# A change to a kernel

A Trainium2 kernel in raw Bass. Each change is traced through the code before it is run; then its result is given, and at the end why.

## The inputs

From the reference program:

~~~python
D_MODEL = 1024
BATCH = 1
SEQ = 256
DEPTH = 4
CHUNK = 64
QBLOCK = 128
ROPE_THETA = 10000.0
NORM_EPS = 1e-6
N_MIXERS = 3
A_HEADS = 8
A_QK_DIM = 64
A_V_DIM = 2 * A_QK_DIM
A_WIDTH = A_HEADS * A_V_DIM
A_QK_WIDTH = A_HEADS * 2 * A_QK_DIM
A_IN = 2 * A_QK_WIDTH + A_WIDTH + A_WIDTH
B_WIDTH = D_MODEL
B_CONV = 31
B_IN = 3 * B_WIDTH
C_HEADS = 8
C_NOPE = 128
C_ROPE = 64
C_QK = C_NOPE + C_ROPE
C_V = 128
C_Q_LORA = 256
C_KV_LORA = 128
C_WIDTH = C_HEADS * C_V
C_IN = C_Q_LORA + C_KV_LORA + C_ROPE + C_WIDTH
N_A = (DEPTH + 2) // 3
N_B = (DEPTH + 1) // 3
N_C = DEPTH // 3
DEPTH_2 = 2
N_EVEN = (DEPTH_2 + 1) // 2
N_ODD = DEPTH_2 // 2
N_Q_HEADS = 8
N_KV_HEADS = 2
HEAD_DIM = 64
Q_GROUP = N_Q_HEADS // N_KV_HEADS
WINDOW = 128
ATTN_BLOCK = 128
ALIBI_MAX = 8.0
CONV_WIDTH_B = D_MODEL // 2
CONV_GROUPS_B = 8
CONV_K_B = 3
Q_DIM = N_Q_HEADS * HEAD_DIM
KV_DIM = N_KV_HEADS * HEAD_DIM
EVEN_IN = Q_DIM + 2 * KV_DIM + 3 * CONV_WIDTH_B
EVEN_MIX = Q_DIM + CONV_WIDTH_B
def setup_inputs(seed=0):
    out = dict(first_inputs(seed))
    for name, value in second_inputs(seed + 1).items():
        if name != "x":
            out[name + "_2"] = value
    return out
def setup_inputs(seed=0):
    import zlib
    import numpy as np
    out = dict(_drawn_inputs(seed))
    spreads = {}
    factors = {'a_norm_g': 3.728,
     'a_q_norm_g': 4.632,
     'a_k_norm_g': 5.767,
     'a_sub_norm_g': 5.764,
     'b_norm_g': 5.924,
     'b_b_in': 8.0,
     'b_conv_b': 8.0,
     'b_ln_g': 8.0,
     'b_ln_b': 8.0,
     'c_norm_g': 5.523,
     'c_cq_norm_g': 8.0,
     'c_ckv_norm_g': 8.0,
     'c_q_norm_g': 8.0,
     'c_k_norm_g': 7.915,
     'norm_mix_2': 3.826,
     'norm_ffn_2': 21.504,
     'hy_q_gain_2': 64.0,
     'hy_k_gain_2': 64.0,
     'hy_sinks_2': 43.152,
     'rg_conv_b_2': 30.162,
     'rg_gate_a_b_2': 64.0,
     'rg_gate_x_b_2': 64.0}
    for name, (base, spread) in spreads.items():
        noise = np.random.default_rng([zlib.crc32(name.encode()), seed]).standard_normal(out[name].shape)
        drawn = base * np.exp(spread * noise) if base else spread * noise
        out[name] = __import__('jax').numpy.asarray(drawn.astype(out[name].dtype))
    for name, factor in factors.items():
        out[name] = (out[name] * factor).astype(out[name].dtype)
    return out
~~~

## The kernel

This version passes the check below. Parts that the changes do not touch are left out, as marked.

~~~python
from contextlib import ExitStack
import numpy as np
import concourse.bass as bass
from concourse import mybir
ALU = mybir.AluOpType
ACT = mybir.ActivationFunctionType
F32 = mybir.dt.float32
F32R = mybir.dt.float32r
I32 = mybir.dt.int32
U32 = mybir.dt.uint32
AX = mybir.AxisListType.X
P = 128
SEQ = 256
TILES = SEQ // P
D = 1024
KC = D // P
EPS = 1e-6
MASKED = -1e30
A_HEADS, A_QK, A_V = 8, 64, 128
A_LAMBDA_INIT = (0.8 - 0.6 * float(np.exp(-0.3 * 0)), 0.8 - 0.6 * float(np.exp(-0.3 * 3)))
CHUNK = 64
CONV_TAPS = 31
C_HEADS, C_NOPE, C_ROPE, C_V = 8, 128, 64, 128
# ... lines 24 to 26 left out
H_HEADS, H_KV_HEADS, H_DIM = 8, 2, 64
# ... lines 28 to 35 left out
FF_STEPS = D_FF // FF_STEP
N_EXPERTS = 8
GRANULE = 2048
RAW = 6
SPLIT = 3
ITEMS = 16
# ... lines 42 to 53 left out
N_ROWS = 64
assert _row <= N_ROWS
SPREAD = {}
# ... lines 57 to 65 left out
def columns(inputs):
    rows = np.zeros((N_ROWS, D), np.float32)
# ... lines 68 to 72 left out
def constants(inputs):
    half = A_QK // 2
# ... lines 75 to 81 left out
    parts = {
# ... lines 83 to 93 left out
    at, col = {}, 0
    for name, a in parts.items():
        at[name] = (col, a.shape[1])
        col += a.shape[1]
    return np.ascontiguousarray(np.concatenate(list(parts.values()), axis=1).astype(np.float32)), at
class Banks:
    SHORT, LONG = 0, 4
    def __init__(self):
        self.turns = {0: 0, 4: 0}
        self.at = {}
        self.order = {}
        self.in_parts = {}
        self.ticks = {}
    def plan(self, name, ring=0, parts=False):
        n = self.turns[ring]
        self.turns[ring] += 1
        self.at[name] = (ring + n % 4, n // 4)
        self.order[name] = len(self.order)
        if parts:
            self.in_parts[name] = len(self.in_parts)
    def again(self, name, before):
        bank, use = self.at[before]
        self.at[name] = (bank, use + 1)
class Steps:
    def __init__(self, eng, sem):
        self.eng, self.sem, self.done = eng, sem, 0
    def link(self, instruction):
        self.done = self.done + 1
        instruction.then_inc(self.sem, 1)
        self.eng.wait_ge(self.sem, self.done)
A_FIRST = (0, 1, 2, 3, 6, 7)
A_BESIDE = (4, 5)
A_UNITS = A_FIRST + A_BESIDE
def a_order():
    order = []
    for n, u in enumerate(A_FIRST):
        order += [("product", 2 * u), ("product", 2 * u + 1)]
        before = A_FIRST[n - 1]
# ... lines 132 to 142 left out
def a_attention_order():
    order = []
    for s in range(ITEMS + 6):
# ... lines 146 to 154 left out
        if s >= 8 and (s - 8) % GROUP == 0:
            order.append(("output", g))
    return order
def piece_name(layer, piece):
    kind, u, half, t = piece
# ... lines 160 to 173 stand in the diff
    return [
        ("low", 0), ("low", 1), gate(0, 0, 0), gate(0, 0, 1), ("lowturn", 0), ("lowturn", 1), gate(0, 1, 0),
# ... lines 176 to 212 left out
    order = []
# ... lines 214 to 226 left out
    order = []
# ... lines 228 to 240 left out
    first, last = [("gates", h) for h in range(4)], [("gates", h) for h in range(4, R_HEADS)]
    return [("x", 0), ("x", 1), ("x", 2)] + first + [("x", 3), ("y", 0)] + last + [("y", 1), ("y", 2), ("y", 3)]
def ffn_order():
    order = []
# ... lines 245 to 254 left out
    order = [one for one in order if one not in early]
    at = order.index(("down", FF_STEPS - 2, 1))
    return order[:at] + early + order[at:]
def moe_order():
    last = FF_STEPS - 1
    order = []
# ... lines 261 to 282 left out
MOE_SHORT = sum(kind != "index" and kind not in DOWN for kind, _ in moe_order())
assert MOE_SHORT % 4 == 0
def plan_banks():
# ... lines 286 to 292 stand in the diff
                banks.ticks[(layer, i)] = len(banks.order)
            elif kind == "piece":
                if i[2] == 0:
                    banks.plan(piece_name(layer, i), Banks.LONG)
# ... lines 297 to 304 left out
        for kind, i in h_order() + h_attention_order():
# ... lines 306 to 326 left out
        for kind, i in c_order() + c_attention_order():
# ... lines 328 to 348 left out
        for kind, i in order:
            banks.plan((layer, kind, i), Banks.LONG if kind == "turn" else Banks.SHORT)
    norm(0)
    in_order("a0", a_order())
    a_attention("a0")
    norm(1)
    for kind, i in b_order():
# ... lines 356 to 361 stand in the diff
    norm(3)
    in_order("a1", a_order())
    a_attention("a1")
    norm(4)
    h_all("h")
    norm(5)
    for kind, j, t in ffn_order():
# ... lines 369 to 372 left out
    for kind, i in r_order():
# ... lines 374 to 385 left out
    for kind, j in moe_order():
        if kind != "index" and kind not in DOWN:
            banks.plan(("moe", kind, j), parts=kind in ("gather", "turn"))
    for half in range(2):
        banks.plan(("moe", "expert", half), Banks.LONG)
    for i in range(2):
        banks.plan(("moe", "scatter", i), Banks.LONG)
    for i in range(2):
        banks.again(("moe", "scatter", 2 + i), ("moe", "expert", i))
# ... lines 395 to 403 stand in the diff
def plan_granules(w, banks):
    granules, first = [], {}
    halves = 0
    def rows(a, c0, c1, col, n):
        return packed(a[P * c0:P * c1, col:col + n])
# ... lines 409 to 413 left out
    def in_piece(a, layer, kind, u, half, col):
# ... lines 415 to 417 left out
        last = (layer, kind, 2 * u + 1) if half == 1 else halves
        granules.append(Granule(rows(a, 4 * half, 4 * half + 4, col, 512), (4, 512), last, banks.ticks[(layer, kind, u, half)] - 1))
# ... lines 420 to 427 stand in the diff
    for layer in ("a0", "b", "c", "a1", "h", "ffn", "r"):
        first[layer] = len(granules)
        if layer[0] == "a":
            j = int(layer[1])
            for u in A_FIRST:
                halved(w["a_w_in"][j], 512 * u, 512, [(layer, "product", 2 * u), (layer, "product", 2 * u + 1)])
            for u in A_BESIDE:
                in_pieces(w["a_w_in"][j], layer, "product", u)
            for n in range(2):
# ... lines 437 to 444 stand in the diff
            for half in range(2):
                in_piece(a, layer, "gate", 0, half, C_HEAD_IN)
            whole(w["c_w_uq"][0], 0, 4 * C_QK, (layer, "q", 3))
            whole(w["c_w_ukv"][0], 0, C_HEADS * (C_NOPE + C_V), (layer, "kv", 7))
# ... lines 449 to 453 left out
        if layer == "h":
            a = w["hy_w_in_2"][0]
            col = {"gate": 768, "shift": 1280, "value": 1792}
# ... lines 457 to 470 left out
        if layer == "ffn":
            for kind, j, t in ffn_order():
                if kind in ("gate", "up") and t == 0:
                    halved(w[f"ffn_w_{kind}_2"][0], FF_STEP * j, FF_STEP, [(layer, kind, j, 0), (layer, kind, j, 1)])
                if kind == "down":
                    half = t
                    row = FF_STEP * j + 2 * P * half
                    src = packed(w["ffn_w_down_2"][0][row:row + 2 * P, :])
                    if j == FF_STEPS - 1 and half == 1:
                        granules.append(Granule(src, (2, D), (layer, "out", 3), banks.order[(layer, "out", 3)]))
                    else:
                        halves += 1
                        before = ("up", j + 1, 1) if j + half < FF_STEPS - 1 else ("turn", FF_STEPS - 1, 1)
                        granules.append(Granule(src, (2, D), halves, banks.order[(layer,) + before]))
        if layer == "r":
# ... lines 486 to 494 left out
            for half in range(2):
                for n in range(2):
                    last = (layer, "out", 2 * n + 1) if half == 1 else halves + 1
                    halves += half == 0
                    granules.append(Granule(rows(a, 4 * half, 4 * half + 4, 512 * n, 512), (4, 512), last, step + n * half))
# ... lines 500 to 505 stand in the diff
    def __init__(self, high, low):
        self.high, self.low = high, low
    def __getitem__(self, index):
        return Parts(self.high[index], self.low[index])
    def rearrange(self, pattern, **sizes):
        return Parts(self.high.rearrange(pattern, **sizes), self.low.rearrange(pattern, **sizes))
class Buffers:
    pass
class Core:
    def __init__(self, nc, ctx, w, consts, const_at, out, banks, plan):
        self.nc, self.w, self.consts, self.out = nc, w, consts, out
        self.banks = banks
        self.granules, self.first_granule, self.halves = plan
        self.engine_steps = {}
        self.split_so_far = {"act": 0, "dve": 0}
        def sb(name, shape, dtype=F32):
            return ctx.enter_context(nc.sbuf_tensor(name, shape, dtype))
        def sem(name):
            return ctx.enter_context(nc.semaphore(name))
        self.psum = ctx.enter_context(nc.psum_tensor("psum", [P, 8, 512], F32))
        self.raw = sb("raw", [P, RAW, GRANULE])
        self.high = sb("high", [P, SPLIT, GRANULE], F32R)
        self.low = sb("low", [P, SPLIT, GRANULE], F32R)
        self.x = sb("x", [P, TILES, D])
        self.h = sb("h", [P, TILES, D])
        self.hT = Parts(sb("hT_high", [P, KC, SEQ], F32R), sb("hT_low", [P, KC, SEQ], F32R))
# ... lines 532 to 534 left out
        self.arena = sb("arena", [P, ARENA])
        self.small = sb("small", [P, 704])
        self.work = sb("work", [P, 16], I32)
        self.index = sb("index", [P, 1], mybir.dt.uint32)
# ... lines 539 to 544 left out
        def const(name):
            col, n = const_at[name]
            return self.const[:, col:col + n]
        self.ident, self.before, self.ones, self.mean = const("ident"), const("before"), const("ones"), const("mean")
# ... lines 549 to 553 left out
        at = 0
# ... lines 555 to 597 left out
        self.router_low_ready = sem("router_low_ready")
        self.stored = sem("stored")
# ... lines 600 to 605 stand in the diff
        self.part_ready = sem("part_ready")
        self.filled = [sem(f"filled_{i}") for i in range(8)]
        self.freed = [sem(f"freed_{i}") for i in range(8)]
# ... lines 609 to 645 left out
        self.conv_ready = sem("conv_ready")
        self.b_mean_gone = sem("b_mean_gone")
        self.b_squares_ready = sem("b_squares_ready")
# ... lines 649 to 651 left out
        self.b_diagonals = sem("b_diagonals")
# ... lines 653 to 693 left out
    def bank(self, name):
        return self.psum[:, self.banks.at[name][0], :]
    def take(self, pe, name, more=0):
        b, use = self.banks.at[name]
        if use > 0:
            pe.wait_ge(self.freed[b], use + more)
    def fill(self, matmul, name):
        matmul.then_inc(self.filled[self.banks.at[name][0]], 1)
    def wait_filled(self, eng, name, more=0):
        b, use = self.banks.at[name]
        eng.wait_ge(self.filled[b], use + 1 + more)
    def release(self, instruction, name):
        instruction.then_inc(self.freed[self.banks.at[name][0]], 1)
    def wait_released(self, eng, name, more=0):
        b, use = self.banks.at[name]
        eng.wait_ge(self.freed[b], use + 1 + more)
    def wait_part(self, eng, name, more=0):
        eng.wait_ge(self.part_ready, self.banks.in_parts[name] + 1 + more)
    def wait_landed(self, eng, g):
        eng.wait_ge(self.landed[g % RAW], 16 * (g // RAW + 1))
# ... lines 714 to 718 left out
    def column(self, name, c, row=0):
        r = VECTOR_ROWS[name][0] + row
        return self.vecs[:, c, r:r + 1]
    def wide(self, name, start=0, n=None):
        col, m = SPREAD[name]
# ... lines 724 to 731 left out
def sync_weights(k, sp):
    for t in range(TILES):
        sp.dma_start(k.x[:, t, :], k.w["x"][0].rearrange("(t p) d -> p t d", p=P)[:, t, :]).then_inc(k.x_landed[t], 16)
    sp.dma_start(k.const[:, 0:k.first_const], k.consts[:, 0:k.first_const]).then_inc(k.const_landed, 16)
    for g, granule in enumerate(k.granules):
        if g == 1:
            sp.dma_start(k.const[:, k.first_const:], k.consts[:, k.first_const:]).then_inc(k.rest_landed, 16)
            sp.dma_start(k.spread[:, :], k.w["spread"][:, 0:N_SPREAD].broadcast_to([P, N_SPREAD])).then_inc(k.spread_landed, 16)
        if g == 4:
            last_loads(k, sp)
        if g >= RAW:
            before = k.granules[g - RAW]
# ... lines 744 to 750 stand in the diff
    engine = "act" if eng is k.nc.scalar else "dve"
    step = name if isinstance(name, int) else k.banks.order[name]
# ... lines 753 to 759 stand in the diff
            if g >= RAW and k.granules[g - RAW].plain and k.granules[g - RAW].step >= step:
                return
            if engine == "act":
                if n >= SPLIT:
                    k.wait_used(eng, split_granules(k)[n - SPLIT].last)
                k.wait_landed(eng, g)
            split(k, eng, n % SPLIT, g % RAW, granule.shape[0] * granule.shape[1], granule.number)
            if limit is not None:
                limit -= 1
                if limit == 0:
                    k.split_so_far[engine] += 1
                    return
        k.split_so_far[engine] += 1
def split_granules(k):
    return [granule for granule in k.granules if not granule.plain]
def split(k, eng, slot, raw_slot, n, number):
    high, low, raw = k.high[:, slot, 0:n], k.low[:, slot, 0:n], k.raw[:, raw_slot, 0:n]
    if eng is k.nc.scalar:
        eng.activation(high, raw, ACT.Copy).then_inc(k.high_ready, 1)
    else:
        eng.wait_ge(k.high_ready, number + 1)
        eng.tensor_tensor(low, raw, high.bitcast(F32), ALU.subtract).then_inc(k.low_ready, 1)
def split_first_piece(k, eng, g):
# ... lines 783 to 785 left out
    for c in range(4):
        high, low, raw = (a[:, g, n * c:n * (c + 1)] for a in (k.high, k.low, k.raw))
        if eng is k.nc.scalar:
            eng.activation(high, raw, ACT.Copy).then_inc(k.first_high if c < 3 else k.high_ready, 1)
        else:
            if c < 3:
                eng.wait_ge(k.first_high, 3 * g + c + 1)
            else:
# ... lines 794 to 801 stand in the diff
    return parts.rearrange("p (c n) -> p c n", c=c)
def three_passes(pe, out, lhs, rhs, start, stop):
    pe.matmul(out, lhs.high, rhs.high, start=start, stop=False)
    pe.matmul(out, lhs.high, rhs.low, start=False, stop=False)
    return pe.matmul(out, lhs.low, rhs.high, start=False, stop=stop)
LAMBDAS_AT = 6144
def last_loads(k, sp):
# ... lines 809 to 811 left out
    sp.dma_start(k.router[:, :, :], k.w["moe_router_2"][0].rearrange("(c p) e -> p c e", p=P)).then_inc(k.router_landed, 16)
def rope_tables(k, v, steps, tables, gain, tile_tables=True):
    half = A_QK // 2
    for t in range(TILES):
        cos, sin = tables[:, 2 * t, :], tables[:, 2 * t + 1, :]
        v.tensor_tensor(cos, k.cos[:, t, :], gain, ALU.mult).then_inc(k.tables_ready, 1)
        v.tensor_tensor(sin[:, 0:half], k.sin[:, t, 0:half], gain[:, half:], ALU.mult).then_inc(k.tables_ready, 1)
        v.tensor_tensor(sin[:, half:], k.sin[:, t, half:], gain[:, 0:half], ALU.mult).then_inc(k.tables_ready, 1)
def setup_lambdas(k, v, junk):
    steps = k.engine_steps["dve"]
# ... lines 822 to 853 left out
NORM_GAIN = [("a_norm_g", 0), ("b_norm_g", 0), ("c_norm_g", 0), ("a_norm_g", 1), ("norm_mix_2", 0), ("norm_ffn_2", 0),
             ("norm_mix_2", 1), ("norm_ffn_2", 1)]
def high_parts(k, act, n, parts):
    gain = NORM_GAIN[n]
    for i in parts:
        name = ("norm", n, i)
        k.wait_filled(act, name)
        for c in (2 * i, 2 * i + 1):
            last = act.activation(k.hT.high[:, c, :], k.bank(name)[:, SEQ * (c % 2):SEQ * (c % 2 + 1)], ACT.Copy,
                                  scale=k.column(gain[0], c, gain[1]))
        last.then_inc(k.part_ready, 1)
def low_parts(k, v, n, parts):
    gain = NORM_GAIN[n]
# ... lines 867 to 873 left out
def half_squares(k, act, layer, half):
    for t in range(TILES):
        k.wait_released(act, (layer, "out", 2 * half + t))
        place = 2 * half + t
        last = act.activation(k.h[:, t, 512 * half:512 * (half + 1)], k.x[:, t, 512 * half:512 * (half + 1)], ACT.Square,
                              scale=float(D) ** -0.5, accum_out=k.half_ms[:, place:place + 1])
# ... lines 880 to 882 left out
    layer = [name for name in RAW_NORM if RAW_NORM[name] == n][0]
# ... lines 884 to 895 left out
def first_rows_squares(k, act, layer):
    for i in (0, 2):
        k.wait_released(act, (layer, "out", i))
    act.activation(k.h[:, 0, :], k.x[:, 0, :], ACT.Square, scale=float(D) ** -0.5, accum_out=k.ms[:, 0:1]).then_inc(k.tile_squares, 1)
# ... lines 900 to 907 left out
        if k.banks.order[name] not in k.added:
# ... lines 909 to 913 left out
            last_rows_squares(k, v, i // 2)
# ... lines 915 to 925 stand in the diff
    act.wait_ge(k.tile_rstd, 2 * at + 2)
    for half in range(2):
        cols = slice(512 * half, 512 * (half + 1))
        act.activation(k.h[:, 1, cols], k.x[:, 1, cols], ACT.Copy, scale=k.rstd[:, 1:2]).then_inc(k.tile_scaled, 1)
def tiled_vector(k, v, n, x_from):
# ... lines 931 to 937 stand in the diff
def tiled_pool(k, pool, n):
    at, steps = tiled_at(n), k.engine_steps["pool"]
# ... lines 940 to 948 left out
    at = tiled_at(n)
# ... lines 950 to 964 left out
def norm_scalar(k, act, n, x_from):
    if n in RAW_NORMS:
        half_squares(k, act, x_from[0][0], 1)
        high_parts(k, act, n, (2, 3))
        if n not in UNSCALED:
            act.wait_ge(k.rstd_ready, untiled(n) + 1)
            act.activation(k.h[:, 0, :], k.x[:, 0, :], ACT.Copy, scale=k.rstd[:, 0:1]).then_inc(k.h_ready, 1)
        ahead(k, act, ("norm", n, 3))
        return
    if n == 0:
        act.wait_ge(k.x_landed[0], 16)
        act.activation(k.h[:, 0, :], k.x[:, 0, :], ACT.Square, scale=float(D) ** -0.5, accum_out=k.ms[:, 0:1]).then_inc(k.ms_ready, 1)
# ... lines 977 to 981 left out
        ahead(k, act, ("norm", n, 3))
        return
    tiled_scalar(k, act, n, x_from)
# ... lines 985 to 1001 stand in the diff
        low_parts(k, v, n, (2, 3))
# ... lines 1003 to 1008 left out
    if n == 0:
# ... lines 1010 to 1023 left out
        ahead(k, v, ("norm", n, 3))
        return
    tiled_vector(k, v, n, x_from)
# ... lines 1027 to 1044 stand in the diff
    if n in TILED:
        tiled_pool(k, pool, n)
# ... lines 1047 to 1049 left out
        steps = k.engine_steps["pool"]
# ... lines 1051 to 1057 left out
def inverse_root(k, pool, ms, rstd, ready, eps=EPS):
    n = ms.shape[1]
    k.engine_steps["pool"].link(pool.tensor_scalar(rstd, ms, eps, None, ALU.add))
    pool.tensor_tensor(rstd, rstd, k.neghalf[:, 0:n], ALU.pow).then_inc(ready, 1)
# ... lines 1062 to 1079 left out
def wait_normed(k, pe, parts):
    n, done = k.normed
    for i in range(done, parts):
        k.wait_released(pe, ("norm", n, i))
    k.normed = (n, max(done, parts))
def products(k, pe, names, g, lhs, kc, n, first=0, halves=2, ready=None, turn=None):
    for half in range(halves):
# ... lines 1087 to 1115 left out
def channel_product(k, pe, name, g):
    wait_split(k, pe, g)
    k.take(pe, name)
    w = granule_parts(k, g, KC)
    for half in range(2):
        out = k.bank(name)[:, SEQ * half:SEQ * (half + 1)]
        for c in range(KC):
            wait_normed(k, pe, c // 2 + 1)
            last = three_passes(pe, out, w[:, c, P * half:P * (half + 1)], k.hT[:, c, :], c == 0, c == KC - 1)
    k.fill(last, name)
def out_tensor(k, pe, layer, ready=None):
# ... lines 1127 to 1134 left out
        if layer in RAW_NORM and i == 1:
# ... lines 1136 to 1141 left out
        if layer in RAW_NORM and n == 0:
# ... lines 1143 to 1150 left out
ATTENTIONS = {"a0": 0, "c": 1, "a1": 2, "h": 3}
WEIGHTED = {"a0": 0, "a1": 1}
SCORE_SCALE = {"c": C_QK ** -0.5, "h": H_DIM ** -0.5}
# ... lines 1154 to 1170 left out
    b.raw = k.h[:, 0, 0:512]
# ... lines 1172 to 1177 left out
    b.y, b.squares = b.q, b.squares2[:, 0, :]
# ... lines 1179 to 1183 left out
GROUP_MS = {"a0": 0, "c": 8, "a1": 26, "h": 34}
Q_EPS = A_QK * EPS
def a_piece(k, pe, layer, piece):
    kind, u, half, t = piece
# ... lines 1188 to 1198 left out
        at = 4 * half + c
        last = three_passes(pe, k.bank(name), lhs[:, at, P * t:P * (t + 1)], w[:, c, :], at == 0, at == KC - 1)
# ... lines 1201 to 1205 left out
    b, layer = a_buffers(k, j), f"a{j}"
    staged0 = STAGED[layer][1]
    n = 0
    for kind, i in a_order():
# ... lines 1210 to 1225 left out
    layer = f"a{j}"
# ... lines 1227 to 1229 left out
    for step, i in a_attention_order():
# ... lines 1231 to 1272 left out
    b, layer = a_buffers(k, j), f"a{j}"
    for kind, i in a_order():
        name = (layer, kind, i)
        bank = k.bank(name)
# ... lines 1277 to 1309 left out
    scale = token_scale(k, act, 3 if layer == "a1" else 0, t)
# ... lines 1311 to 1315 left out
    layer = f"a{j}"
# ... lines 1317 to 1360 left out
    layer = f"a{j}"
    steps = k.engine_steps["dve"]
# ... lines 1363 to 1424 left out
    b, layer = a_buffers(k, j), f"a{j}"
    steps = k.engine_steps["dve"]
# ... lines 1427 to 1461 left out
def rotate_raw(k, v, steps, squares, cos, sin, b, out, name):
    half = A_QK // 2
    def grouped(a):
        return a.rearrange("p (g d) -> p g d", g=8)
    raw, direct, swapped = grouped(k.bank(name)), grouped(b.direct), grouped(b.swapped)
# ... lines 1467 to 1474 left out
def rotate(k, v, steps, bank, rstd, groups, cos, sin, b, out, name):
    half = A_QK // 2
# ... lines 1477 to 1479 left out
    raw, direct, swapped = grouped(b.raw), grouped(b.direct), grouped(b.swapped)
# ... lines 1481 to 1488 left out
    b, layer = a_buffers(k, j), f"a{j}"
# ... lines 1490 to 1494 left out
    steps = k.engine_steps["pool"]
# ... lines 1496 to 1514 left out
def b_buffers(k):
    k.reset_arena()
    b = Buffers()
    b.padded = k.carve(KC, CONV_TAPS - 1 + SEQ)
# ... lines 1519 to 1525 stand in the diff
    spare, rest = k.carve(n), k.h[:, :, :].rearrange("p t d -> p (t d)")
    b.rstd = rest[:, 0:SEQ]
# ... lines 1528 to 1584 stand in the diff
        for half in range(2):
            c, cols = 2 * pair + half, slice(SEQ * half, SEQ * (half + 1))
# ... lines 1587 to 1592 stand in the diff
        act.activation(b.squares[:, c, :], b.conv[:, c, :], ACT.Square).then_inc(k.b_squares_ready, 1)
    name = ("b", "squares")
    k.wait_filled(act, name)
    for t in range(TILES):
        tile = slice(P * t, P * (t + 1))
        act.activation(b.root[:, tile], k.bank(name)[:, tile], ACT.Sqrt, bias=k.b_eps).then_inc(k.b_root_ready, 1)
    act.wait_ge(k.b_root_ready, TILES)
    act.sem_inc(k.freed[k.banks.at[name][0]], 1)
    for n in range(len(B_UNITS) + 1):
# ... lines 1602 to 1607 stand in the diff
            last.then_inc(k.b_silu_ready, 1)
        if n >= 1:
            part = unit_of(n - 1)
            act.wait_ge(k.b_gated, n)
            act.activation(k.yT.high[part], b.squares[part], ACT.Copy).then_inc(k.b_high_ready, 1)
    out_scalar(k, act, "b")
def b_vector(k, v):
    b = b_buffers(k)
    steps = k.engine_steps["dve"]
# ... lines 1617 to 1619 left out
    def gate(pair):
# ... lines 1621 to 1623 left out
        for half in range(2):
# ... lines 1625 to 1630 left out
        v.sem_inc(k.b_pair_done, 1)
    def taps(pair):
        for tap in range(TENSOR_TAPS, CONV_TAPS):
            if tap == NEXT_GATE and pair < 3:
                gate(pair + 1)
            for half in range(2):
                c = 2 * pair + half
# ... lines 1638 to 1663 stand in the diff
        v.tensor_tensor(b.conv[:, c, :], b.conv[:, c, :], k.bank(("b", "sum"))[:, 0:SEQ], ALU.subtract).then_inc(k.b_mean_gone, 1)
    v.wait_ge(k.b_mean_gone, KC)
    v.sem_inc(k.freed[k.banks.at[("b", "sum")][0]], 1)
# ... lines 1667 to 1670 left out
    def normed(n):
        part, t = unit_of(n), B_UNITS[n][0]
        v.tensor_tensor(b.conv[part], b.conv[part], over_groups(b.rstd[:, P * t:P * (t + 1)], 2), ALU.mult).then_inc(k.b_normed, 1)
    def gated(n):
        part = unit_of(n)
        v.wait_ge(k.b_silu_ready, n + 1)
        v.tensor_tensor(b.squares[part], b.squares[part], b.gate[part], ALU.mult).then_inc(k.b_gated, 1)
# ... lines 1678 to 1704 left out
    b.squares = k.carve(2, 512)
# ... lines 1706 to 1708 left out
    b.low, b.junk = a[:, 0:1024].rearrange("p (s n) -> p s n", s=2), b.squares
# ... lines 1710 to 1717 left out
    kind, u, half, t = piece
# ... lines 1719 to 1732 left out
        at = 4 * half + c
        last = three_passes(pe, k.bank(name), lhs[:, at, P * t:P * (t + 1)], w[:, c, :], at == 0, at == KC - 1)
# ... lines 1735 to 1741 left out
    for kind, i in c_order():
# ... lines 1743 to 1746 left out
        bank = k.bank(name)
# ... lines 1748 to 1778 left out
    for step, i in c_attention_order():
# ... lines 1780 to 1824 left out
    for kind, i in c_order():
# ... lines 1826 to 1835 left out
        bank = k.bank(name)
# ... lines 1837 to 1848 left out
        if kind in ("q", "kv"):
# ... lines 1850 to 1917 left out
    steps = k.engine_steps["dve"]
# ... lines 1919 to 1928 left out
        kind, i = turns[n]
        ahead(k, v, ("c", kind, i))
        v.wait_ge(k.c_squares, n - 1)
        col, squares = 8 * ((base + n) % 4), b.squares[:, n % 2, :]
        last = v.tensor_reduce(k.group_ms[:, col:col + 2], squares[:, 0:2 * C_NOPE].rearrange("p (h n) -> p h n", h=2), AX, ALU.add)
# ... lines 1934 to 1940 left out
        bank, low, root = k.bank(name), b.low[:, i, :], roots(n, 3)
# ... lines 1942 to 1951 left out
        bank, tile = k.bank(name), slice(P * i, P * (i + 1))
# ... lines 1953 to 1962 left out
        half = C_ROPE // 2
        cos, sin = b.q_tables[:, 2 * t, :], b.q_tables[:, 2 * t + 1, :]
        direct, swapped, summed = (a.rearrange("p (h n) -> p h n", h=2) for a in (b.direct, b.swapped, b.summed))
        raw = q[:, 2 * P:3 * P].rearrange("p (h n) -> p h n", h=2)
# ... lines 1967 to 1972 left out
        gain = k.wide("c_q_norm_g", 0, C_NOPE)
# ... lines 1974 to 2004 left out
    steps = k.engine_steps["dve"]
    base, scale = ITEMS * ATTENTIONS["c"], SCORE_SCALE["c"]
# ... lines 2007 to 2053 left out
    half = C_ROPE // 2
# ... lines 2055 to 2063 left out
    for kind, i in c_order():
        if kind in ("low", "q", "kv"):
# ... lines 2066 to 2079 left out
    b.squares = k.carve(2, 512)
# ... lines 2081 to 2084 left out
    b.conv = k.carve(4, SEQ)
    b.raw = k.carve(512)
# ... lines 2087 to 2100 left out
        last = three_passes(pe, out, w[:, c, P * half:P * (half + 1)], k.hT[:, c, :], c == 0, c == KC - 1)
# ... lines 2102 to 2104 left out
    u, half, t = piece
# ... lines 2106 to 2116 left out
        last = three_passes(pe, k.bank(name), k.yT[:, 4 * half + c, P * t:P * (t + 1)], w[:, c, :], half == 1 and c == 0, half == 0 and c == 3)
# ... lines 2118 to 2126 left out
    for kind, i in h_order():
        name = ("h", kind, i)
        if kind in ("q", "kv"):
# ... lines 2130 to 2143 left out
    for step, i in h_attention_order():
# ... lines 2145 to 2192 left out
    for kind, i in h_order():
# ... lines 2194 to 2198 left out
        bank = k.bank(name)
# ... lines 2200 to 2571 left out
def r_vector(k, v):
# ... lines 2573 to 2580 left out
    def conv(pair):
# ... lines 2582 to 2679 left out
def round_granules():
    order, granules, halves = moe_order(), [], 0
# ... lines 2682 to 2693 left out
    return granules, halves
ROUND_GRANULES, ROUND_HALVES = round_granules()
ROUND = len(ROUND_GRANULES)
assert ROUND % RAW == 0 and ROUND % SPLIT == 0
# ... lines 2698 to 2707 stand in the diff
    first = k.first_granule["moe"]
    if eng is k.nc.scalar:
        eng.wait_ge(k.landed[(first + i) % RAW], 16 * ((first + i) // RAW + 1) + 16 * (ROUND // RAW) * t)
    split(k, eng, round_number(k, i, 0) % SPLIT, (first + i) % RAW, GRANULE, round_number(k, i, t))
# ... lines 2712 to 2735 left out
def moe_pool(k, pool):
    b = moe_buffers(k)
    rows = k.w["rows"]
# ... lines 2739 to 2827 left out
def gather_scalar(k, act, b, name, i, more):
    k.wait_filled(act, name, more)
    for c in range(4 * i, 4 * i + 4):
        last = act.activation(b.tokens.high[:, c, :], k.bank(name)[:, P * (c % 4):P * (c % 4 + 1)], ACT.Copy,
                              scale=k.column("norm_ffn_2", c, 1))
# ... lines 2833 to 2855 left out
def moe_round_tensor(k, pe, b, t, by_rows):
    more = short_turns(t)
    first = isinstance(t, int) and t == 0
    i_granule = 0
    for kind, i in moe_order():
# ... lines 2861 to 2867 stand in the diff
                    else:
# ... lines 2869 to 2907 left out
        if kind in DOWN:
# ... lines 2909 to 2915 stand in the diff
                    if start:
# ... lines 2917 to 2926 left out
def round_parts(k, i, c):
    slot = round_number(k, i, 0) % SPLIT
    parts = Parts(k.high[:, slot, :], k.low[:, slot, :])
    return parts.rearrange("p (c n) -> p c n", c=c)
def moe_scalar(k, act):
# ... lines 2932 to 2937 left out
    def one_round(t, by_rows):
        more = short_turns(t)
        done = SPLIT
        for index, (kind, i) in enumerate(moe_order()):
            name = ("moe", kind, i)
            if (kind, i) != ("turn", FF_STEPS - 1):
                done = split_round(k, act, done, index, t)
# ... lines 2945 to 2981 left out
def moe_vector(k, v):
# ... lines 2983 to 3013 left out
    def put(expert, second):
        for tile in range(TILES):
            column = k.place[:, second, tile, expert:expert + 1] if isinstance(expert, int) else \
# ... lines 3017 to 3043 left out
    def weigh(expert):
        column = k.weight[:, :, expert:expert + 1] if isinstance(expert, int) else k.weight[:, :, bass.ds(expert, 1)]
# ... lines 3046 to 3202 left out
WEIGHTS = ("a_w_in", "a_w_out", "b_w_in", "b_w_out", "c_w_in", "c_w_uq", "c_w_ukv", "c_w_out", "hy_w_in_2", "hy_w_out_2",
# ... lines 3204 to 3220 left out
def kernel(**inputs):
# ... lines 3222 to 3243 left out
    w["base"] = nc.dram_tensor("base", (SEQ + SLOTS, D), F32, kind="Internal").ap()
# ... lines 3245 to 3249 left out
~~~

## The check

Each version is built for the chip and then run in the instruction-level simulator with its race detector on. The run must end, and the outputs must be finite and agree with the reference within bounds. A version can fail by a data race, a semaphore race, a deadlock, NaN or inf, wrong values, a read of memory that it has not written, or a refusal by the build. The simulator fills memory that was never written with NaN and refuses most reads of bytes that still belong to an earlier tile.

## Change 1, to the kernel above

~~~diff
--- before.py
+++ after.py
@@ -160,14 +160,18 @@
     return (layer, kind, 2 * u + t)
 B_PRODUCTS = [(kind, pair) for pair in range(4) for kind in (1, 0)] + [(2, pair) for pair in range(4)]
 TENSOR_TAPS = 7
-NEXT_GATE = 25
+NEXT_GATE = 21
 def b_order():
     order = []
-    for i in range(len(B_PRODUCTS)):
+    for i in range(len(B_PRODUCTS) - 1):
         order.append(("product", i))
-        if i % 2 == 1 and 3 <= i < 10:
-            order.append(("taps", i // 2 - 1))
+        if i % 2 == 1 and 3 <= i < 8:
+            order.append(("taps", i // 2))
+        if i == 7:
+            order.append(("taps", 0))
     return order
+TAPS_ORDER = [i for kind, i in b_order() if kind == "taps"]
+LAST_PRODUCT = ("b", "product", len(B_PRODUCTS) - 1)
 def c_order():
     def gate(u, half, t):
         return ("piece", ("gate", u, half, t))
@@ -286,7 +290,7 @@
     banks = Banks()
     def norm(n):
         for i in range(2 if n in RAW_NORMS else 0, 4):
-            banks.plan(("norm", n, i), parts=n != 1)
+            banks.plan(("norm", n, i), parts=True)
     def a_attention(layer):
         for kind, i in a_attention_order():
             if kind == "step":
@@ -356,6 +360,7 @@
         banks.plan(("b", kind, i), Banks.LONG if kind == "taps" else Banks.SHORT)
     banks.plan(("b", "sum"), Banks.LONG)
     banks.plan(("b", "squares"), Banks.LONG)
+    banks.plan(LAST_PRODUCT)
     out("b")
     norm(2)
     c_all("c")
@@ -395,9 +400,10 @@
     return banks
 MOE_PARTS = 2 + FF_STEPS
 class Granule:
-    def __init__(self, src, shape, last, step, plain=False):
-        self.src, self.shape, self.last, self.step, self.plain = src, shape, last, step, plain
+    def __init__(self, src, shape, last, step, plain=False, pool=False):
+        self.src, self.shape, self.last, self.step, self.plain, self.pool = src, shape, last, step, plain, pool
         self.number = 0
+        self.lows = 0
 def packed(a):
     c, n = a.shape[0] // P, a.shape[1]
     return a.reshape(c, P, n).transpose(1, 0, 2).reshape(P, c * n)
@@ -420,8 +426,8 @@
     def in_pieces(a, layer, kind, u):
         for half in range(2):
             in_piece(a, layer, kind, u, half, 512 * u)
-    def whole(a, col, n, last, plain=False):
-        granules.append(Granule(rows(a, 0, a.shape[0] // P, col, n), (a.shape[0] // P, n), last, banks.order[last], plain))
+    def whole(a, col, n, last, pool=False):
+        granules.append(Granule(rows(a, 0, a.shape[0] // P, col, n), (a.shape[0] // P, n), last, banks.order[last], pool=pool))
     def out(layer, a):
         for n in range(2):
             halved(a, 512 * n, 512, [(layer, "out", 2 * n), (layer, "out", 2 * n + 1)])
@@ -437,8 +443,10 @@
                 in_pieces(w["a_w_out"][j], layer, "out", n)
         if layer == "b":
             for i, (kind, pair) in enumerate(B_PRODUCTS):
-                whole(w["b_w_in"][0], D * kind + 2 * P * pair, 2 * P, (layer, "product", i), plain=True)
+                whole(w["b_w_in"][0], D * kind + 2 * P * pair, 2 * P, (layer, "product", i), pool=i >= 2)
             out(layer, w["b_w_out"][0])
+            for granule in granules[-4:-1]:
+                granule.pool = True
         if layer == "c":
             a = w["c_w_in"][0]
             halved(a, 0, C_HEAD_IN, [(layer, "low", 0), (layer, "low", 1)])
@@ -500,6 +508,9 @@
     first["moe"] = len(granules)
     for before, granule in zip(granules, granules[1:]):
         granule.number = before.number + (not before.plain)
+    for pool in (False, True):
+        for i, granule in enumerate(granule for granule in granules if granule.pool == pool and not granule.plain):
+            granule.lows = i
     return granules, first, halves
 ARENA = 12320
 class Parts:
@@ -600,6 +611,7 @@
         self.landed = [sem(f"granule_landed_{i}") for i in range(RAW)]
         self.high_ready = sem("high_ready")
         self.low_ready = sem("low_ready")
+        self.pool_low_ready = sem("pool_low_ready")
         self.first_high = sem("first_high")
         self.first_low = sem("first_low")
         self.half_done = sem("half_done")
@@ -744,7 +756,7 @@
             if before.plain:
                 k.wait_used(sp, before.last)
             else:
-                sp.wait_ge(k.low_ready, before.number + 1)
+                wait_low(k, sp, before)
         c, n = granule.shape
         sp.dma_start(k.raw[:, g % RAW, 0:c * n], k.w["weights"][g][:, 0:c * n]).then_inc(k.landed[g % RAW], 16)
 def ahead(k, eng, name, limit=None):
@@ -753,7 +765,7 @@
     while k.split_so_far[engine] < len(k.granules):
         g = k.split_so_far[engine]
         granule = k.granules[g]
-        if not granule.plain:
+        if not granule.plain and not (engine == "dve" and granule.pool):
             n = granule.number
             if n >= SPLIT and split_granules(k)[n - SPLIT].step >= step:
                 return
@@ -794,8 +806,16 @@
                 eng.wait_ge(k.high_ready, g + 1)
             eng.tensor_tensor(low, raw, high.bitcast(F32), ALU.subtract).then_inc(k.first_low if c < 3 else k.low_ready, 1)
     k.split_so_far["act" if eng is k.nc.scalar else "dve"] = g + 1
+def wait_low(k, eng, granule):
+    eng.wait_ge(k.pool_low_ready if granule.pool else k.low_ready, granule.lows + 1)
 def wait_split(k, pe, g):
-    pe.wait_ge(k.low_ready, k.granules[g].number + 1)
+    wait_low(k, pe, k.granules[g])
+def pool_low(k, pool, g):
+    granule = k.granules[g]
+    n, slot = granule.shape[0] * granule.shape[1], granule.number % SPLIT
+    pool.wait_ge(k.high_ready, granule.number + 1)
+    pool.tensor_tensor(k.low[:, slot, 0:n], k.raw[:, g % RAW, 0:n], k.high[:, slot, 0:n].bitcast(F32), ALU.subtract)\
+        .then_inc(k.pool_low_ready, 1)
 def granule_parts(k, g, c):
     n, slot = k.granules[g].shape[1], k.granules[g].number % SPLIT
     parts = Parts(k.high[:, slot, 0:c * n], k.low[:, slot, 0:c * n])
@@ -915,11 +935,11 @@
 def tiled_scalar(k, act, n, x_from):
     at, layer = tiled_at(n), x_from[0][0]
     first_rows_squares(k, act, layer)
-    if n == 4:
+    if n in (1, 4):
         ahead(k, act, k.banks.ticks[(layer, "out", 0, 1)], 1)
     act.wait_ge(k.tile_rstd, 2 * at + 1)
     act.activation(k.h[:, 0, :], k.x[:, 0, :], ACT.Copy, scale=k.rstd[:, 0:1]).then_inc(k.tile_scaled, 1)
-    if n == 4:
+    if n in (1, 4):
         ahead(k, act, k.banks.ticks[(layer, "out", 0, 1)], 1)
     if n == 6:
         ahead(k, act, (layer, "out", 3), 1)
@@ -931,7 +951,7 @@
     layer = x_from[0][0]
     add_last(k, v, layer)
     v.wait_ge(k.tile_rstd, 2 * tiled_at(n) + 2)
-    if n == 4:
+    if n in (1, 4):
         ahead(k, v, k.banks.ticks[(layer, "out", 0, 1)], 1)
     if n == 6:
         ahead(k, v, (layer, "out", 3))
@@ -985,17 +1005,11 @@
     gain = NORM_GAIN[n]
     for i in range(4):
         name = ("norm", n, i)
-        if n == 1 and i % 2 == 0:
-            continue
         k.wait_filled(act, name)
         for c in (2 * i, 2 * i + 1):
             src = k.bank(name)[:, SEQ * (c % 2):SEQ * (c % 2 + 1)]
-            dst = b_buffers(k).hT[:, c, :] if n == 1 else k.hT.high[:, c, :]
-            last = act.activation(dst, src, ACT.Copy, scale=k.column(gain[0], c, gain[1]))
-        if n == 1:
-            k.release(last, name)
-        else:
-            last.then_inc(k.part_ready, 1)
+            last = act.activation(k.hT.high[:, c, :], src, ACT.Copy, scale=k.column(gain[0], c, gain[1]))
+        last.then_inc(k.part_ready, 1)
     ahead(k, act, ("norm", n, 3))
 def norm_vector(k, v, n, x_from):
     if n in RAW_NORMS:
@@ -1027,18 +1041,12 @@
     gain = NORM_GAIN[n]
     for i in range(4):
         name = ("norm", n, i)
-        if n == 1 and i % 2 == 1:
-            continue
         k.wait_filled(v, name)
-        if n != 1:
-            k.wait_part(v, name)
+        k.wait_part(v, name)
         for c in (2 * i, 2 * i + 1):
             src = k.bank(name)[:, SEQ * (c % 2):SEQ * (c % 2 + 1)]
-            if n == 1:
-                last = v.tensor_scalar(b_buffers(k).hT[:, c, :], src, k.column(gain[0], c, gain[1]), None, ALU.mult)
-            else:
-                last = v.scalar_tensor_tensor(k.hT.low[:, c, :], src, k.column(gain[0], c, gain[1]),
-                                              k.hT.high[:, c, :].bitcast(F32), ALU.mult, ALU.subtract)
+            last = v.scalar_tensor_tensor(k.hT.low[:, c, :], src, k.column(gain[0], c, gain[1]),
+                                          k.hT.high[:, c, :].bitcast(F32), ALU.mult, ALU.subtract)
         k.release(last, name)
     ahead(k, v, ("norm", n, 3))
 def norm_pool(k, pool, n):
@@ -1519,7 +1527,6 @@
     b.conv = k.carve(KC, SEQ)
     b.gate = k.carve(KC, SEQ)
     b.squares = k.carve(KC, SEQ)
-    b.hT = b.squares
     b.gate_in = k.carve(2, 2 * SEQ)
     b.root = k.carve(SEQ)
     n = 2 * TENSOR_TAPS * P
@@ -1528,57 +1535,62 @@
     b.diagonals = [a.rearrange("p (c k q) -> p c k q", c=2, k=TENSOR_TAPS) for a in (spare, rest[:, SEQ:SEQ + n])]
     return b
 def b_pool(k, pool):
-    b = b_buffers(k)
-    k.wait_filled(pool, ("norm", 1, 3))
-    for pair in range(4):
-        if pair >= 2:
-            k.wait_filled(pool, ("b", "taps", pair - 2))
-        for half in range(2):
-            for tap in range(TENSOR_TAPS):
-                last = pool.tensor_scalar(b.diagonals[pair % 2][:, half, tap, :], k.ident, k.column("b_conv_w", 2 * pair + half, tap),
-                                          None, ALU.mult)
-        last.then_inc(k.b_diagonals, 1)
+    for g in range(k.first_granule["b"], k.first_granule["c"]):
+        if k.granules[g].pool:
+            pool_low(k, pool, g)
+def b_diagonals(k, act, b, i):
+    pair = TAPS_ORDER[i]
+    if i >= 2:
+        k.wait_filled(act, ("b", "taps", TAPS_ORDER[i - 2]))
+    for half in range(2):
+        for tap in range(TENSOR_TAPS):
+            last = act.activation(b.diagonals[i % 2][:, half, tap, :], k.ident, ACT.Copy, scale=k.column("b_conv_w", 2 * pair + half, tap))
+    last.then_inc(k.b_diagonals, 1)
+def b_begin_conv(k, act, b, pair):
+    name = ("b", "taps", pair)
+    k.wait_filled(act, name)
+    for half in range(2):
+        c = 2 * pair + half
+        last = act.activation(b.conv[:, c, :], k.bank(name)[:, SEQ * half:SEQ * (half + 1)], ACT.Identity, bias=k.column("b_conv_b", c))
+    k.release(last, name)
 def b_tensor(k, pe):
     b = b_buffers(k)
     for kind, i in b_order():
         name = ("b", kind, i)
         if kind == "product":
-            g = k.first_granule["b"] + i
-            k.wait_landed(pe, g)
-            k.take(pe, name)
-            w = k.raw[:, g % RAW, :].rearrange("p (c n) -> p c n", c=KC)
-            for half in range(2):
-                for c in range(KC):
-                    wait_normed(k, pe, c // 2 + 1)
-                    last = pe.matmul(k.bank(name)[:, SEQ * half:SEQ * (half + 1)], w[:, c, P * half:P * (half + 1)], b.hT[:, c, :],
-                                     start=(c == 0), stop=(c == KC - 1))
+            channel_product(k, pe, name, k.first_granule["b"] + i)
         else:
-            pe.wait_ge(k.b_diagonals, i + 1)
+            at = TAPS_ORDER.index(i)
+            pe.wait_ge(k.b_diagonals, at + 1)
             pe.wait_ge(k.b_pair_done, i + 1)
             k.take(pe, name)
             for half in range(2):
                 for tap in range(TENSOR_TAPS):
-                    last = pe.matmul(k.bank(name)[:, SEQ * half:SEQ * (half + 1)], b.diagonals[i % 2][:, half, tap, :],
+                    last = pe.matmul(k.bank(name)[:, SEQ * half:SEQ * (half + 1)], b.diagonals[at % 2][:, half, tap, :],
                                      b.padded[:, 2 * i + half, tap:tap + SEQ], start=(tap == 0), stop=(tap == TENSOR_TAPS - 1))
-        k.fill(last, name)
-    for name, what, ready in (("sum", b.conv, k.conv_ready), ("squares", b.squares, k.b_squares_ready)):
-        k.take(pe, ("b", name))
-        for c in range(KC):
-            pe.wait_ge(ready, c + 1)
-            last = pe.matmul(k.bank(("b", name))[:, 0:SEQ], k.mean, what[:, c, :], start=(c == 0), stop=(c == KC - 1))
-        k.fill(last, ("b", name))
+            k.fill(last, name)
+    k.take(pe, ("b", "sum"))
+    for at, c in enumerate(CONV_ORDER):
+        pe.wait_ge(k.conv_ready, at + 1)
+        last = pe.matmul(k.bank(("b", "sum"))[:, 0:SEQ], k.mean, b.conv[:, c, :], start=(at == 0), stop=(at == KC - 1))
+    k.fill(last, ("b", "sum"))
+    k.take(pe, ("b", "squares"))
+    for c in range(KC):
+        pe.wait_ge(k.b_squares_ready, c + 1)
+        last = pe.matmul(k.bank(("b", "squares"))[:, 0:SEQ], k.mean, b.squares[:, c, :], start=(c == 0), stop=(c == KC - 1))
+    k.fill(last, ("b", "squares"))
+    channel_product(k, pe, LAST_PRODUCT, k.first_granule["b"] + LAST_PRODUCT[2])
     out_tensor(k, pe, "b", k.b_mixed)
+CONV_ORDER = (2, 3, 4, 5, 6, 7, 0, 1)
 B_UNITS = [(t, pair) for first in (0, 2) for t in range(TILES) for pair in (first, first + 1)]
 def unit_of(n):
     t, pair = B_UNITS[n]
     return slice(None), slice(2 * pair, 2 * pair + 2), slice(P * t, P * (t + 1))
 def b_scalar(k, act):
     b = b_buffers(k)
-    for i, (kind, pair) in enumerate(B_PRODUCTS):
-        if kind == 0:
-            continue
+    def gate_product(i):
+        kind, pair = B_PRODUCTS[i]
         name = ("b", "product", i)
-        ahead(k, act, name)
         k.wait_filled(act, name)
         if kind == 1 and pair >= 2:
             act.wait_ge(k.b_pair_done, pair - 1)
@@ -1587,6 +1599,14 @@
             dst = b.gate_in[:, pair % 2, cols] if kind == 1 else b.gate[:, c, :]
             last = act.activation(dst, k.bank(name)[:, cols], ACT.Sigmoid if kind == 1 else ACT.Silu, bias=k.column("b_b_in", c, kind))
         k.release(last, name)
+    for i in range(len(B_PRODUCTS) - 1):
+        ahead(k, act, ("b", "product", i))
+        if i in (2, 4, 6, 7):
+            b_diagonals(k, act, b, (2, 4, 6, 7).index(i))
+        if i in (4, 6, 8):
+            b_begin_conv(k, act, b, i // 2 - 1)
+        if B_PRODUCTS[i][0] != 0:
+            gate_product(i)
     ahead(k, act, ("b", "squares"))
     for c in range(KC):
         act.wait_ge(k.b_mean_gone, c + 1)
@@ -1602,6 +1622,9 @@
         if n < len(B_UNITS):
             t, pair = B_UNITS[n]
             tile = slice(P * t, P * (t + 1))
+            if n == 3:
+                gate_product(LAST_PRODUCT[2])
+                ahead(k, act, ("b", "out", 0))
             act.wait_ge(k.b_normed, n + 1)
             for c in (2 * pair, 2 * pair + 1):
                 last = act.activation(b.squares[:, c, tile], b.conv[:, c, tile], ACT.Silu, scale=k.column("b_ln_g", c), bias=k.column("b_ln_b", c))
@@ -1638,26 +1661,29 @@
                 window, weight = b.padded[:, c, tap:tap + SEQ], k.column("b_conv_w", c, tap)
                 if tap > TENSOR_TAPS:
                     v.wait_ge(steps.sem, steps.done - 1)
-                if tap == TENSOR_TAPS:
+                if tap == TENSOR_TAPS and pair == 0:
                     last = v.tensor_scalar(b.conv[:, c, :], window, weight, k.column("b_conv_b", c), ALU.mult, ALU.add)
                 else:
+                    if tap == TENSOR_TAPS and half == 0:
+                        k.wait_filled(v, ("b", "taps", pair))
+                        k.wait_released(v, ("b", "taps", pair))
                     last = v.scalar_tensor_tensor(b.conv[:, c, :], window, weight, b.conv[:, c, :], ALU.mult, ALU.add)
-                last.then_inc(steps.sem, 1)
-                steps.done += 1
-        name = ("b", "taps", pair)
-        k.wait_filled(v, name)
-        for half in range(2):
-            c = 2 * pair + half
-            v.wait_ge(steps.sem, steps.done - 1 + half)
-            last = v.tensor_tensor(b.conv[:, c, :], b.conv[:, c, :], k.bank(name)[:, SEQ * half:SEQ * (half + 1)], ALU.add)
-            last.then_inc(k.conv_ready, 1)
-        v.wait_ge(k.conv_ready, 2 * pair + 2)
-        v.sem_inc(k.freed[k.banks.at[name][0]], 1)
+                if tap == CONV_TAPS - 1 and pair > 0:
+                    last.then_inc(k.conv_ready, 1)
+                else:
+                    last.then_inc(steps.sem, 1)
+                    steps.done += 1
     gate(0)
     for pair in range(4):
-        if pair == 3:
-            ahead(k, v, ("b", "sum"))
         taps(pair)
+    name = ("b", "taps", 0)
+    k.wait_filled(v, name)
+    v.wait_ge(steps.sem, steps.done)
+    for half in range(2):
+        last = v.tensor_tensor(b.conv[:, half, :], b.conv[:, half, :], k.bank(name)[:, SEQ * half:SEQ * (half + 1)], ALU.add)
+        last.then_inc(k.conv_ready, 1)
+    v.wait_ge(k.conv_ready, KC)
+    v.sem_inc(k.freed[k.banks.at[name][0]], 1)
     ahead(k, v, ("b", "squares"))
     k.wait_filled(v, ("b", "sum"))
     for c in range(KC):
@@ -2698,10 +2724,12 @@
 def round_number(k, i, t):
     before = k.granules[-1]
     return before.number + 1 + i + ROUND * t
+def round_lows(k, i, t):
+    return round_number(k, i, t) + 1 - sum(granule.pool for granule in k.granules)
 def load_round(k, sp, t, expert):
     for i, (kind, j, half, _, _) in enumerate(ROUND_GRANULES):
         slot = (k.first_granule["moe"] + i) % RAW
-        sp.wait_ge(k.low_ready, round_number(k, i - RAW, t) + 1)
+        sp.wait_ge(k.low_ready, round_lows(k, i - RAW, t))
         src = k.w["moe_weights"][bass.ds(expert, 1), i].rearrange("e p n -> (e p) n")
         sp.dma_start(k.raw[:, slot, :], src).then_inc(k.landed[slot], 16)
 def split_one(k, eng, i, t):
@@ -2861,7 +2889,7 @@
         name = ("moe", kind, i)
         if kind in ("gate", "up"):
             for half in range(2):
-                pe.wait_ge(k.low_ready, round_number(k, i_granule, t) + 1)
+                pe.wait_ge(k.low_ready, round_lows(k, i_granule, t))
                 if kind == "gate" and i == 0:
                     if first:
                         k.wait_released(pe, ("moe", "first", half))
@@ -2909,7 +2937,7 @@
             k.wait_released(pe, ("moe", "turn", i), more)
             for half in DOWN[kind]:
                 start, stop = i == 0 and half == 0, i == FF_STEPS - 1 and half == 1
-                pe.wait_ge(k.low_ready, round_number(k, i_granule, t) + 1)
+                pe.wait_ge(k.low_ready, round_lows(k, i_granule, t))
                 w = round_parts(k, i_granule, 2)
                 for n in range(2):
                     out = ("moe", "expert", n)
~~~

### Trace

1. Hunks in order.
- `NEXT_GATE` goes from 25 to 21. `b_order` emits products 0 to 10 with reordered taps. `TAPS_ORDER` and `LAST_PRODUCT` are new.
- Norm 1 now has parts. `LAST_PRODUCT` is planned after "squares".
- `Granule` gains `pool` and `lows`. The b products from 2 on, and three b out granules, become pool granules.
- `pool_low_ready`, `wait_low`, `pool_low` and `round_lows` are new, and `ahead` skips pool granules on DVE.
- `tiled_scalar` and `tiled_vector` run `ahead` for n = 1 as well. Norm 1 writes `k.hT` high and low.
- `b_pool` makes low parts. ACT builds the diagonals and seeds `b.conv`.
- `b_tensor` uses `channel_product` and `CONV_ORDER`. `b_scalar` defers product 11.
- The DVE taps loop signals `conv_ready` on the last tap of pairs 1 to 3.

2. Orders. B_PRODUCTS is 0:(1,0), 1:(0,0), 2:(1,1), 3:(0,1), 4:(1,2), 5:(0,2), 6:(1,3), 7:(0,3), 8 to 11:(2,0..3). The tap condition holds at i = 3, 5 and 7, giving T1, T2, T3, and T0 follows T3. PE runs 0,1,2,3,T1,4,5,T2,6,7,T3,T0,8,9,10, sum, squares, 11. The plan has the same order per ring. Product 11 is still the twelfth SHORT entry of b and reuses product 7's bank, which DVE's gate(3) frees. In the LONG ring, sum reuses T1's bank and squares T2's, and ACT frees both through `b_begin_conv`.

3. Are the low counts right? `lows` counts within each class, and each class has one engine incrementing its own semaphore in granule order. For MoE the count once round granule i's low is made is N - pool + i + 1, with N the number of split granules. `round_lows` gives `round_number + 1 - sum(pool)`, the same number. Pool granules lie only in b, so the last six before MoE have none, and i - RAW is right too. Twelve granules gained numbers and 12 % 3 = 0; the slots in any case come from the same numbers everywhere.

4. Can Pool write a low slot while PE reads it? `pool.wait_ge(k.high_ready, granule.number + 1)` follows ACT's split, and ACT first does `k.wait_used(... [n - SPLIT].last)`. Raw has landed by then, since ACT waited for it. The next load waits through `wait_low(k, sp, before)`. Pool touches only SBUF. This is ordered.

5. Does DVE's skip stall anything? In `ahead`, DVE takes b0 and b1, passes b2 to b11 and out0 to out2, and stops at out3, because out0's step is later than squares. Its low follows in a later `ahead`. The load of b7 needs b1's low, made by the end of norm 1. For n = 1 the extra `ahead` calls mirror n = 4: b0 to b2 are eligible, and b0 and b1 are not pool granules. The a0 lines that decide how far ACT got earlier are left out.

6. Deadlock among ACT, PE and DVE.
- ACT i=2: ahead to granule 4, diagonals 0, sigmoid of product 2.
- ACT i=4: ahead to granule 6, diagonals 1, then `b_begin_conv` of pair 1 waits for T1. T1 needs `b_pair_done` 2 from gate(1), inside DVE taps(0) at tap 21, which needs only products 2 and 3. This closes.
- ACT i=6: diagonals 2 wait for T1, and pair 2's start waits for T2. That needs gate(2) inside taps(1), which needs the seed from i=4, sigmoid 4 and product 5. Granule 5 is split by i=3.
- ACT i=7 and 8: diagonals 3 wait for T2. Pair 3 waits for T3, whose gate(3) in taps(2) needs products 6 and 7. T0 then needs four diagonals, present after i=7.
- The tail: `ahead(("b","squares"))` splits out1 on the use of product 10. Product 11 is filled after squares, ACT meets it at n == 3, and unit 5 is the first to use pair 3's gate. No cycle appears.

7. New ACT operands. `ACT.Copy` with a `[P,1]` scale on `k.ident`, and `ACT.Identity` with a `[P,1]` bias reading PSUM and writing fp32 SBUF, are within the engine's affine form. `diagonals[1]` covers `k.h` columns 256 to 2047 (256 + 1792 = 2048). The norm 1 transposes of `k.h` are done, since ACT waited for `("norm", 1, 3)`. Slot `at % 2` on PE matches `i % 2` on ACT.

8. Norm 1: ACT writes `hT.high` and increments `part_ready`, DVE waits with `wait_part`, writes low and releases. The plan now has `parts=True`, so the index matches. `channel_product` waits on those releases. Whether `yT` shares bytes with `hT` is in left-out lines.

9. DVE taps for pair 1, first trips. At tap 7 half 0 there is a wait for filled and released, so both ACT seeds are complete. Let the tap 7 increments be S+1 (half 0) and S+2 (half 1). At tap 8 half 0, `v.wait_ge(steps.sem, steps.done - 1)` waits S+1, its own predecessor; it then makes done S+3. Half 1 waits S+2, again its own predecessor. The `- 1` is right only because each half's instruction raises `done` by one. A middle trip at tap 15 keeps the alternation.

10. Last trip, tap 30. Let tap 29 half 0 carry value E-1 and half 1 carry E, so done = E.
- Half 0 waits E-1, its own predecessor. Then `if tap == CONV_TAPS - 1 and pair > 0: last.then_inc(k.conv_ready, 1)` leaves `steps.done` at E.
- Half 1 waits `steps.done - 1` = E-1 again. It reads and rewrites `b.conv[:, 2*pair+1, :]`, last written by the instruction carrying E.

Does another wait cover E? Between tap 29 half 1 and tap 30 half 1 stand only tap 30 half 0 and these waits; the gate comes at tap 21, and the filled and released waits at tap 7. Nothing waits E or the half 0 `conv_ready`. The removed code counted this with `steps.done - 1 + half` at its equivalent point. The new branch has no such term.

11. Does DVE queue order close it? The Trainium skill's VectorE page says DRAIN is no data-visibility fence, and same-engine read-after-write needs a semaphore. It also measured one intervening op hiding staleness on silicon, so values could be right. The ordering is still unexpressed, and the race detector looks at ordering. The gap occurs for channels 3, 5 and 7 on every schedule. Pair 0 increments `steps` at tap 30 and is then covered by `v.wait_ge(steps.sem, steps.done)`.

12. The remaining tail: the pair 0 additions signal `conv_ready` 7 and 8, matching `CONV_ORDER`. DVE waits for KC before freeing T0's bank, and the mean subtraction follows that wait.

13. Weighing: bank plan, low counts and the cross-engine cycle all close. The off-by-one at tap 30 half 1 does not: a read and write of `b.conv` with its previous write unawaited. The forecast is a data race report, first on channel 3. The remaining doubt is whether the detector treats one intervening DVE instruction as an order.

Verdict before the run: it fails with a data race (chance of passing: 9 in 100).

### Result

The version failed with a data race.

~~~text
RaceCondition: Single-core race (core 0)
READ(arena) without proper synchronization with prior op WRITE(arena) which is DVE instruction #349, but this READ is only synchronized with DVE instructions through #348.
Prior Instruction I-10353 : DVE TensorScalarPtr wait:S[dve_own]>=206 out=[dt.float32@arena_set+3056:[[12320, 128], [1, 256]]] in=[dt.float32@arena_set+887:[[12320, 128], [1, 256]], dt.float32@const_set+394:[[1680, 128], [1, 1]], dt.float32@arena_set+3056:[[12320, 128], [1, 256]]] op0=AluOpType.mult reverse0=False op1=AluOpType.add reverse1=False apply_transpose=False is_tensor_scalar_addr=False is_scalar_tensor_tensor=True is_tensor_tensor_scan=False negate_second_output=False  update:S[dve_own]++1
Current Instruction I-10357 : DVE TensorScalarPtr wait:S[dve_own]>=207 out=[dt.float32@arena_set+3056:[[12320, 128], [1, 256]]] in=[dt.float32@arena_set+888:[[12320, 128], [1, 256]], dt.float32@const_set+395:[[1680, 128], [1, 1]], dt.float32@arena_set+3056:[[12320, 128], [1, 256]]] op0=AluOpType.mult reverse0=False op1=AluOpType.add reverse1=False apply_transpose=False is_tensor_scalar_addr=False is_scalar_tensor_tensor=True is_tensor_tensor_scan=False negate_second_output=False  update:S[conv_ready]++1
~~~

## Trying a fix

Step 10 found this. I-10353 is channel 3's tap 29 write (offset 3056), carrying `dve_own` 208; I-10357, tap 30 half 1, waits only for 207. The `steps.done - 1` wait must add one there for pairs 1 to 3, keeping the `conv_ready` signal.

~~~diff
--- before.py
+++ after.py
@@ -1661,5 +1661,6 @@
                 window, weight = b.padded[:, c, tap:tap + SEQ], k.column("b_conv_w", c, tap)
                 if tap > TENSOR_TAPS:
-                    v.wait_ge(steps.sem, steps.done - 1)
+                    uncounted = half if tap == CONV_TAPS - 1 and pair > 0 else 0
+                    v.wait_ge(steps.sem, steps.done - 1 + uncounted)
                 if tap == TENSOR_TAPS and pair == 0:
                     last = v.tensor_scalar(b.conv[:, c, :], window, weight, k.column("b_conv_b", c), ALU.mult, ALU.add)
~~~

Half 1 of tap 30 now waits for the full `steps.done`, which its own tap 29 write has already been queued to reach, so channels 3, 5 and 7 are ordered and no deadlock is added. Pair 0 still raises `done` at tap 30 and keeps its wait. No count or space changes. The remaining risk is a second fault behind the first, such as `yT` sharing bytes with `hT` while product 11 is pending, which left-out lines decide. Chance of passing: 80 in 100.

The patched version deadlocked.

~~~text
DeadlockException: Deadlock detected!
simulate(): machine quiescent with 53 timeline(s) still parked — deadlock:
  core 0 I-10594: parked on SemWait { wait: SyncWait { sync_type: semaphore, id: 185, ant_name: Some("b_high_ready"), wait_mode: sem_ge_imm, wait_value: Some(3), wait_reg: None }, receive_overhead_ns: 7 }
  core 0 I-10595: parked on DeviceAcquire { device: Engine { engine: DVE, component: WAIT_STAGE }, role: OTHER, parts: DeviceParts { mask: 65535, mode: 0 } }
  core 0 I-10597: parked on DeviceAcquire { device: Engine { engine: DVE, component: WAIT_STAGE }, role: OTHER, parts: DeviceParts { mask: 65535, mode: 0 } }
  core 0 I-10599: parked on DeviceAcquire { device: Engine { engine: DVE, component: WAIT_STAGE }, role: OTHER, parts: DeviceParts { mask: 65535, mode: 0 } }
[cut]
~~~

### A second try, on top of the first

The race is gone; a deadlock it hid now shows. I-10594 on DVE waits for `b_high_ready` 3, ACT's increment in the turn n == 3, which begins with `gate_product` and `ahead(k, act, ("b", "out", 0))`. The product closes: its high part was split by i = 10, and its bank came free with gate(3). The unlimited `ahead` then splits out2, against product 11, and likely out3, if the left-out `halved` gives out0's granule a step below `("b", "out", 0)`. Out3 reuses out0's slot, so ACT would wait for PE's first output matmuls; those need mixed rows whose third high part ACT has yet to write. The message is cut before ACT, so this rests on the code. The repair must stop after out2, the only granule product 11 releases; `out_scalar` likely splits out3.

~~~diff
--- before.py
+++ after.py
@@ -1625,5 +1625,5 @@
             if n == 3:
                 gate_product(LAST_PRODUCT[2])
-                ahead(k, act, ("b", "out", 0))
+                ahead(k, act, ("b", "out", 0), 1)
             act.wait_ge(k.b_normed, n + 1)
             for c in (2 * pair, 2 * pair + 1):
~~~

With the limit of 1, ACT splits only out2, whose slot product 11 has released and whose load waits for product 8's low part from Pool. ACT then reaches unit 3 and raises `b_high_ready` to 3. Out3 moves to a later `ahead`, after all high parts. The risk is that the cycle lies in left-out lines instead, or that `out_scalar` has no `ahead` early enough for out3; a race in the output tail could also follow. Chance of passing: 64 in 100.

The patched version passed the check.

The run confirms that both patches together remove the race and the deadlock; neither was tested alone in a passing run, and the version was not run on a chip. The first patch orders exactly the missing pair. The limit of 1 cures the stall and gives up nothing that could have finished there. It can change the program only where the unlimited call would go on past out2, and out3 is the next granule in the list, so the two runs bear out the try's reading of the left-out `halved`; ACT's own parked wait is not in the printed message. Moving the unlimited `ahead` below the unit loop is another place to mend, and it was not run.

## Why change 1 failed

For the race, the rule is in the message: a read must be synchronized with the prior write, same engine included. In the earlier kernel every tap did `steps.done += 1`, so the fixed `- 1` always reached the instruction's own predecessor.

The VectorE page also says DRAIN does not secure a same-engine read-after-write, yet measured on trn2 that one intervening DVE op removes the staleness. Tap 30 half 0 stands between, so the checker objects while a chip probably reads right values; not run on a chip.

For the deadlock, the rule is that an engine running ahead must not wait for work that needs what it issues later in its own queue. Before the change the unit loop of `b_scalar` held no `ahead`, so no weight split stood between one unit's high part and the next.

The trace in hindsight. The forecast of a data race, first on channel 3, was right, and step 10 decided it. The result settles step 13's doubt: one intervening DVE instruction does not count as an order for the detector. Step 6's "No cycle appears", and step 13's claim that the cross-engine cycle closes, are refuted: with only the race mended the version deadlocked. Step 6 followed the `ahead` to squares and the unit that first needs product 11, but not the unlimited `ahead` to out0 at `n == 3`. The limit of 1 is what the patched version adds over the deadlocked one. Steps 5 and 8 left a0's progress and the bytes of `yT` to left-out lines; the patched version shows that neither fails the check.

To carry over. When a change moves some instructions of an interleaved chain to another semaphore, recount every `done - k` wait after them: the fixed offset holds only while each instruction between increments the counted one. When it puts an unlimited run-ahead call inside a loop, check each item that the call can reach against what the same engine still has to issue.
